# A change to a kernel

A Trainium2 kernel in Tile. Each change is traced through the code before it is run; then its result is given, and at the end why.

## The inputs

From the reference program:

~~~python
D_MODEL = 2048
BATCH = 1
SEQ = 512
DEPTH = 1
DEC_BATCH = 1
DEC_SEQ = 64
PAST_LEN = 512
CHUNK = 64
N_HEADS = 8
HEAD_DIM = 128
ATTN_W = N_HEADS * HEAD_DIM
CONV_GROUPS = 8
CONV_CH = D_MODEL - ATTN_W
CONV_WIDTH = 3
IN_COLS = 3 * ATTN_W + 3 * CONV_CH
D_FF = ((8 * D_MODEL + 3 * 256 - 1) // (3 * 256)) * 256
QBLOCK = 128
EPS = 1e-6
kernel_name = "stick_breaking_shortconv_hybrid_stream_step"
_drawn_inputs = setup_inputs
def setup_inputs(seed: int = 0) -> dict:
    key = jax.random.key(seed)
    ks = jax.random.split(key, 20)
    f32 = jnp.float32
    nrm = lambda k, shape, s: jax.random.normal(k, shape, f32) * s
    return {
        "x_prompt": nrm(ks[0], (BATCH, SEQ, D_MODEL), 1.0),
        "x_sample": nrm(ks[1], (DEC_BATCH, DEC_SEQ, D_MODEL), 1.0),
        "cache_k": nrm(ks[2], (DEPTH, DEC_BATCH, PAST_LEN, N_HEADS, HEAD_DIM), 1.0),
        "cache_v": nrm(ks[3], (DEPTH, DEC_BATCH, PAST_LEN, N_HEADS, HEAD_DIM), 1.0),
        "state_conv": nrm(ks[4], (DEPTH, DEC_BATCH, CONV_WIDTH - 1, CONV_CH), 1.0),
        "g_norm1": 1.0 + nrm(ks[5], (DEPTH, D_MODEL), 0.01),
        "w_in": nrm(ks[6], (DEPTH, D_MODEL, IN_COLS), D_MODEL ** -0.5),
        "g_q": 1.0 + nrm(ks[7], (DEPTH, HEAD_DIM), 0.01),
        "g_k": 1.0 + nrm(ks[8], (DEPTH, HEAD_DIM), 0.01),
        "conv_w": nrm(ks[9], (DEPTH, CONV_WIDTH, CONV_CH), CONV_WIDTH ** -0.5),
        "g_attn_out": 1.0 + nrm(ks[10], (DEPTH, ATTN_W), 0.01),
        "g_conv_out": 1.0 + nrm(ks[11], (DEPTH, CONV_CH), 0.01),
        "w_out": nrm(ks[12], (DEPTH, D_MODEL, D_MODEL), D_MODEL ** -0.5),
        "g_norm2": 1.0 + nrm(ks[13], (DEPTH, D_MODEL), 0.01),
        "w_gate": nrm(ks[14], (DEPTH, D_MODEL, D_FF), D_MODEL ** -0.5),
        "w_up": nrm(ks[15], (DEPTH, D_MODEL, D_FF), D_MODEL ** -0.5),
        "w_down": nrm(ks[16], (DEPTH, D_FF, D_MODEL), D_FF ** -0.5),
    }
def setup_inputs(seed=0):
    import zlib
    import numpy as np
    out = dict(_drawn_inputs(seed))
    spreads = {}
    factors = {'g_norm1': 3.739,
     'g_q': 8.0,
     'g_k': 5.404,
     'g_attn_out': 47.129,
     'g_conv_out': 43.536,
     'g_norm2': 31.593,
     'state_conv': 3.977}
    for name, (base, spread) in spreads.items():
        noise = np.random.default_rng([zlib.crc32(name.encode()), seed]).standard_normal(out[name].shape)
        drawn = base * np.exp(spread * noise) if base else spread * noise
        out[name] = __import__('jax').numpy.asarray(drawn.astype(out[name].dtype))
    for name, factor in factors.items():
        out[name] = (out[name] * factor).astype(out[name].dtype)
    return out
~~~

## The kernel

This version passes the check below. Parts that the changes do not touch are left out, as marked.

~~~python
import heapq
import math
from contextlib import ExitStack
import concourse.bass as bass
import concourse.tile as tile
from concourse import mybir
from concourse.masks import make_identity
from concourse._compat import with_exitstack
F32 = mybir.dt.float32
F32R = mybir.dt.float32r
AF = mybir.ActivationFunctionType
ALU = mybir.AluOpType
PSUM = bass.MemoryType.PSUM
P = 128
TP = 512
TS = 64
T = TP + TS
HALF = T // 2
# ... lines 19 to 23 left out
NG = 8
# ... lines 25 to 31 left out
NP = KD // 2
NFP = NFF // 2
DC = D // 256
# ... lines 35 to 44 left out
def down_calls():
    done, calls, gone = [0] * DC, [], 0
    for d, a, b in DOWN:
        assert done[d] == a and b <= gone + SLOTS
        done[d] = b
        calls.append([p + SLOTS for p in range(gone, min(done)) if p + SLOTS < NFP])
        gone = min(done)
    assert gone == NFP
# ... lines 53 to 80 left out
):
# ... lines 82 to 92 left out
    rpool = ctx.enter_context(tc.tile_pool(name="rpool", bufs=1, side="left"))
    tmp = ctx.enter_context(tc.tile_pool(name="tmp", bufs=2, side="left"))
# ... lines 95 to 98 left out
    acon = tc.alloc_tile_pool(name="acon", bufs=1, side="left")
# ... lines 100 to 121 left out
    UNITS = [(kind, fp, 0, NP) for fp in range(1, NFP) for kind in ("gate", "up")]
# ... lines 123 to 129 left out
        src, nk, ncol = specs[i]
# ... lines 131 to 138 left out
    def weight_parts(raw, hi, lo, a, b, lo_eng):
        nc.scalar.copy(out=hi[:, a:b], in_=raw[:, a:b])
        lo_eng.tensor_tensor(out=lo[:, a:b], in0=raw[:, a:b], in1=hi[:, a:b].bitcast(F32), op=ALU.subtract)
# ... lines 142 to 175 left out
    def split(hi, lo, src, lo_eng=None):
        nc.scalar.copy(out=hi, in_=src)
        (lo_eng or nc.vector).tensor_tensor(out=lo, in0=src, in1=hi.bitcast(F32), op=ALU.subtract)
    def parts(name):
        t = tmp.tile([P, 2, HALF], F32R, tag="hl", name=name)
# ... lines 181 to 201 left out
    nc.vector.tensor_scalar(out=mneg, in0=m01, scalar1=-NEG, scalar2=NEG, op0=ALU.mult, op1=ALU.add)
# ... lines 203 to 207 left out
    nc.vector.tensor_scalar(out=sneg, in0=s01, scalar1=-NEG, scalar2=NEG, op0=ALU.mult, op1=ALU.add)
    ps_z = tc.alloc_tile_pool(name="ps_z", bufs=1, space=PSUM)
    def misc(name):
        return ps_z.tile([P, 512], F32, tag="misc", name=name, bufs=2)
# ... lines 212 to 224 left out
    def turn_vectors():
        ps = misc("ps_vec")
# ... lines 227 to 239 left out
    apool = tc.alloc_tile_pool(name="apool", bufs=1, side="left")
# ... lines 241 to 246 left out
    R1 = rpool.tile([P, T], F32, tag="R", name="R1", bufs=2)
    XCH = ((0, 1), (1, 2), (2, 4), (4, 6), (6, 8), (8, 12), (12, 16))
    SCH = ((0, 4), (4, 8), (8, 16))
    ssx = rpool.tile([P, 5, len(XCH)], F32, name="ssx")
# ... lines 251 to 262 left out
    def turn_samples(c):
        k0, k1 = SCH[c]
        pss = misc(f"psx_s{c}")
# ... lines 266 to 268 left out
    def turn_x(kt, c, k, sc, pss):
        psx = ps_z.tile([P, 512], F32, tag=f"z{kt % 3}", name=f"psx{kt}")
# ... lines 271 to 274 left out
        elif kt < KD - 1:
            st = hpool.tile([P, T], F32, tag="st", name=f"st{kt}", bufs=7)
        else:
            st = rpool.tile([P, T], F32, tag="R", name=f"st{kt}", bufs=2)
# ... lines 279 to 282 left out
        st = st.rearrange("p (i t) -> p i t", i=2)
# ... lines 284 to 288 left out
        nc.vector.scalar_tensor_tensor(out=lo, in0=st, scalar=g1c[:, kt : kt + 1], in1=hi.bitcast(F32),
                                       op0=ALU.mult, op1=ALU.subtract)
    squares = [(c, i) for c in range(len(XCH)) for i in range(4)] + [(c, 4) for c in range(len(SCH))]
    def square(c, i):
        src = xin[c][:, i, :] if i < 4 else xsn[c]
# ... lines 294 to 302 left out
    with tc.manual_schedule(engines={mybir.EngineType.Activation, mybir.EngineType.DVE, mybir.EngineType.SP}):
        raw, raw3, src = weight_raw(0)
# ... lines 305 to 327 left out
        for kt in range(KD + LAG):
# ... lines 329 to 338 left out
            if kt == 0:
                psg = misc("ps_g1")
# ... lines 341 to 349 left out
            if kt == 16:
                nc.vector.tensor_tensor(out=lo1[:, :1024], in0=raws[1][:, :1024], in1=hi1[:, :1024].bitcast(F32),
                                        op=ALU.subtract)
                weight_parts(raws[1], hi1, lo1, 1024, 2048, nc.vector)
            if kt >= 4 and not (kt >= 9 and kt % 2) and kt != 14 and squares and XCH[squares[0][0]][1] <= kt:
                square(*squares.pop(0))
# ... lines 356 to 359 left out
        while squares:
            square(*squares.pop(0))
        nc.sync.dma_start(out=xt_dram[KD - 1], in_=stores[0][1])
        turn_vectors()
        ssr = rpool.tile([P, 5], F32, name="ssr")
        nc.vector.reduce_sum(out=ssr, in_=ssx, axis=mybir.AxisListType.X)
        nc.vector.tensor_scalar(out=ssr, in0=ssr, scalar1=1.0 / D, scalar2=EPS, op0=ALU.mult, op1=ALU.add)
        rst = rpool.tile([P, 5], F32, name="rst")
        nc.gpsimd.tensor_tensor(out=rst, in0=ssr, in1=nhalf, op=ALU.pow)
    def row_scale():
        psr = misc("ps_r1")
        psr2 = misc("ps_r1s")
# ... lines 372 to 378 left out
    def rsqrt_mean(dst, src, n, width, ms=None, t=None):
        if ms is None:
            ms = tmp.tile([P, HALF], F32, tag="ms", name="ms", bufs=1)[:, :width]
            t = tmp.tile([P, HALF], F32, tag="t", name="t", bufs=1)[:, :width]
        y = tmp.tile([P, HALF], F32, tag="y", name="y")[:, :width]
        nc.vector.tensor_scalar(out=ms, in0=src, scalar1=1.0 / n, scalar2=EPS, op0=ALU.mult, op1=ALU.add)
# ... lines 385 to 388 left out
        nc.vector.scalar_tensor_tensor(out=dst, in0=t, scalar=1.5, in1=y, op0=ALU.add, op1=ALU.mult)
    def channel_sums(src_hi, src_lo, a, b, name):
        ps = misc(name)[:, : b - a]
# ... lines 392 to 407 left out
    def project(evac, banks=(None, None), defer=None, then=None):
# ... lines 409 to 411 left out
        for bank, (a, b) in zip(banks, HALVES):
            if bank:
                ps = ps_z.tile([P, 512], F32, tag=bank, name="pjz")[:, :HALF]
# ... lines 415 to 421 left out
    def add_squares(acc, src, first):
        if first:
            nc.scalar.activation(out=acc, in_=src, func=AF.Square)
        else:
            sq = tmp.tile([P, HALF], F32, tag="sq", name="sqm")
            nc.scalar.activation(out=sq, in_=src, func=AF.Square)
            nc.gpsimd.tensor_tensor(out=acc, in0=acc, in1=sq, op=ALU.add)
    turns = {}
    def put_mix(g, i, src, gcol, acc, first):
        turns["mx"] = turns.get("mx", 0) + 1
        if "mx" in bt and turns["mx"] % 3 == 0:
            t = bt["mx"]
        else:
            t = tmp.tile([P, 2, HALF], F32R, tag="hl", name="mx")
        nc.scalar.activation(out=t[:, 0], in_=src, func=AF.Copy, scale=gcol)
        add_squares(acc, src, first)
        nc.vector.scalar_tensor_tensor(out=t[:, 1], in0=src, scalar=gcol, in1=t[:, 0].bitcast(F32),
                                       op0=ALU.mult, op1=ALU.subtract)
        nc.gpsimd.dma_start(out=mix_dram[i, g].rearrange("f p t -> p f t"), in_=t.bitcast(F32))
    def head_forms():
# ... lines 442 to 449 left out
        for k in range(NH // 2):
# ... lines 451 to 457 left out
            def put(f, src, lo_eng):
                t = bt["stage"][:, turn[0] % NP]
# ... lines 460 to 465 left out
            for f, out, a, b in ((5, b11, b12, b11), (7, b12, b12, b22), (6, b22, b22, b11), (4, b21, b21, b22)):
                nc.gpsimd.tensor_tensor(out=out, in0=a, in1=b, op=ALU.subtract)
# ... lines 468 to 470 left out
            if k == 1:
                bt["raw"] = apool.tile([P, 2048], F32, tag="oa", name="raw_c")
# ... lines 473 to 475 left out
    def group_scale(acc, dst, rows_of):
        four = cpool.tile([P, 2, 2, HALF], F32R, tag="uc", name="sqg")
        for i, (a, b) in enumerate(HALVES):
# ... lines 479 to 482 left out
            ms, t = (tmp.tile([P, HALF], F32, tag=tag, name=tag + "g") for tag in ("r", "sq"))
            rsqrt_mean(dst[:, a:b], ss, 8 * P, HALF, ms, t)
            yield rows_of
    acc_a = rpool.tile([P, T], F32, tag="R", name="acc_a", bufs=2)
    def x_sums():
# ... lines 488 to 490 left out
        stt, tt = nc.vector.scalar_tensor_tensor, nc.vector.tensor_tensor
# ... lines 492 to 495 left out
        for j in range(NP):
# ... lines 497 to 502 left out
            stt(out=b11, in0=b12, scalar=ge, in1=b11, op0=ALU.mult, op1=ALU.subtract)
            yield 8
            stt(out=b12, in0=b12, scalar=ge, in1=b22, op0=ALU.mult, op1=ALU.subtract)
# ... lines 506 to 508 left out
            tt(out=b22, in0=b22, in1=b11, op=ALU.subtract)
            yield 8
            stt(out=b21, in0=b21, scalar=go, in1=b22, op0=ALU.mult, op1=ALU.subtract)
# ... lines 512 to 517 left out
    def norm_evac(name, gcol, dst_f, dst_hi, dst_lo, first, after=None):
        E = t1.tile([P, T], F32, tag="E", name=f"E{name}", bufs=2)
        def rest(a, b, sh, sl):
# ... lines 521 to 524 left out
            r = tmp.tile([P, HALF], F32, tag="r", name="r")
# ... lines 526 to 532 left out
        def evac(ps, a, b):
            nc.vector.tensor_tensor(out=E[:, a:b], in0=ps, in1=R1[:, a:b], op=ALU.mult)
            sq = tmp.tile([P, HALF], F32, tag="sq", name="sq")
# ... lines 536 to 540 left out
    def to_tokens(src, name, dst):
        pa = misc(f"{name}a")
# ... lines 543 to 546 left out
        pb = misc(f"{name}b")
        nc.tensor.transpose(pb[:, :P], src[:, T - P : T], ident)
        nc.scalar.copy(out=dst[:, 4, :], in_=pb[:, :P])
    def softplus(dst, ps, scratch):
# ... lines 551 to 553 left out
        nc.vector.scalar_tensor_tensor(out=dst, in0=ps, scalar=0.0, in1=scratch, op0=ALU.max, op1=ALU.add)
    kw = dict(start=False, skip_group_check=True)
    def attend(h, st):
        yield 15 + (9 if h == 0 else 0)
        qf, qh, ql, kf, kh, kl, kcT, cV = (st[n] for n in ("qf", "qh", "ql", "kf", "kh", "kl", "kcT", "cV"))
        z = [ps_z.tile([P, 512], F32, tag=f"z{i}", name=f"z{i}") for i in range(3)]
# ... lines 560 to 573 left out
        for b in (2, 1, 0):
# ... lines 575 to 582 left out
            if b == 2:
                nc.gpsimd.tensor_tensor(out=pb[2][:, P:], in0=pb[2][:, P:], in1=pb[3], op=ALU.add)
# ... lines 585 to 587 left out
            if b == 1:
                nc.gpsimd.tensor_tensor(out=pb[1][:, P:], in0=pb[1][:, P:], in1=pb[2], op=ALU.add)
# ... lines 590 to 592 left out
        zs = misc("zs")
# ... lines 594 to 603 left out
        def weights(b):
            for i in ((2, 3) if b == 2 else (b,)):
                nc.vector.scalar_tensor_tensor(out=zb[i][:, :P], in0=zb[i][:, :P], scalar=0.0, in1=mneg,
                                               op0=ALU.min, op1=ALU.add)
# ... lines 608 to 629 left out
        po = misc("po")
# ... lines 631 to 643 left out
        for b in (2, 1, 0):
            nc.gpsimd.tensor_tensor(out=sums[:, b * TS : (b + 1) * TS], in0=sums[:, (b + 1) * TS : (b + 2) * TS],
                                    in1=sp[:, (b + 1) * TS : (b + 2) * TS], op=ALU.add)
        split(sh, sl, sp)
        yield 18
        cz = misc("cz")
# ... lines 650 to 655 left out
        nc.vector.tensor_tensor(out=ws[:, TS:], in0=cz[:, :320], in1=zc, op=ALU.add)
        nc.vector.scalar_tensor_tensor(out=ws[:, 320:], in0=ws[:, 320:], scalar=0.0, in1=sneg,
                                       op0=ALU.min, op1=ALU.add)
        nc.scalar.activation(out=ws[:, TS:], in_=ws[:, TS:], func=AF.Exp)
        yield 16
        os_ = misc("os")
# ... lines 662 to 668 left out
    def values(h, st, Ev):
# ... lines 670 to 677 left out
        st.update(vtok=vtok, vh=vh, vl=vl)
    def keys_cached(st, lag):
        yield lag
        kc = misc("kc")
# ... lines 682 to 686 left out
        st = {}
# ... lines 688 to 718 left out
    head_mode.close()
    cstate = rpool.tile([P, 2, 2, NG], F32, name="cstate")
    bt = {}
    def open_b():
        pipe.flush()
        t1.release()
        bt["pool"] = bpool = tc.alloc_tile_pool(name="bpool", bufs=1, reuse_waits="tile", side="left")
        bt["stage"] = bpool.tile([P, NP, 2, HALF], F32R, tag="t3", name="hf")
        for q in (1, 2):
            load_sum(q)
        bt["acc"] = acon.tile([P, T], F32, tag="ac", name="acc_c")
        pipe.spawn(head_forms(), 2)
    def load_sum(q):
        t = bt[q] = bt["pool"].tile([P, NP, 2, HALF], F32R, tag=f"t{q}", name=f"xs_t{q}")
        nc.sync.dma_start(out=t.bitcast(F32), in_=xs_dram[q].rearrange("j f p t -> p j f t"))
    def open_units():
        cx = apool.tile([P, 1024 + UW + 2 * HALF], F32, tag="ob", name="cx")
        bt["mx"] = cx[:, 1024 + UW :].rearrange("p (f t) -> p f t", t=HALF).bitcast(F32R)
        bt["s1"] = cx[:, :1024].rearrange("p (j c) -> p j c", c=P)
        bt["c"] = cx[:, 1024 : 1024 + UW - 2]
    uc = cpool.tile([P, UC], F32, tag="uc", name="uc")
    u = uc[:, :UW]
    def taps(g):
        return bt["c"] if g % 2 and g >= STD else uc[:, UW + 4 : 2 * UW + 2]
    def begin_u(g):
        nc.gpsimd.memset(u[:, 0:2], 0.0)
        for r in range(2):
            nc.gpsimd.tensor_copy(u[:, TP + 2 + r : TP + 3 + r], col("st", r * NG + g))
    def put_u(a, b, x, y):
        e = min(b, TP)
        nc.vector.tensor_tensor(out=u[:, a + 2 : e + 2], in0=x[:, : e - a], in1=y[:, : e - a], op=ALU.mult)
        if b > TP:
            nc.vector.tensor_tensor(out=u[:, TP + 4 :], in0=x[:, e - a :], in1=y[:, e - a :], op=ALU.mult)
    def end_u(g):
        nc.gpsimd.tensor_copy(cstate[:, 0, :, g], u[:, TP : TP + 2])
        nc.gpsimd.tensor_copy(cstate[:, 1, :, g], u[:, UW - 2 : UW])
        c = taps(g)
        nc.scalar.activation(out=c, in_=u[:, 0 : UW - 2], func=AF.Copy, scale=col("cw", g))
        for r in (1, 2):
            nc.vector.scalar_tensor_tensor(out=c, in0=u[:, r : UW - 2 + r], scalar=col("cw", r * NG + g), in1=c,
                                           op0=ALU.mult, op1=ALU.add)
    def put_o(g, i, t):
        a, b = HALVES[i]
        c, e = taps(g), min(b, TP)
        nc.vector.tensor_tensor(out=t[:, : e - a], in0=t[:, : e - a], in1=c[:, a:e], op=ALU.mult)
        if b > TP:
            nc.vector.tensor_tensor(out=t[:, e - a :], in0=t[:, e - a :], in1=c[:, TP + 2 :], op=ALU.mult)
        put_mix(g, i, t, col("gc", g), bt["acc"][:, a:b], g == 0)
    def conv_group(g):
        gates = []
        def evac_gc(ps, a, b):
            t = tmp.tile([P, HALF], F32, tag="sq", name="gcr")
            nc.vector.tensor_tensor(out=t, in0=ps, in1=R1[:, a:b], op=ALU.mult)
            nc.vector.tensor_tensor(out=t, in0=t, in1=R1[:, a:b], op=ALU.mult)
            gates.append(t)
        project(evac_gc)
        begin_u(g)
        project(lambda ps, a, b: put_u(a, b, ps, gates[a // HALF]),
                then=(lambda: call_columns(range(2))) if g == STD - 1 else None)
        def evac_gb(ps, a, b):
            if not bt:
                open_b()
            if a == 0:
                end_u(g)
            t = tmp.tile([P, HALF], F32, tag="y", name="gbr")
            nc.vector.tensor_tensor(out=t, in0=ps, in1=R1[:, a:b], op=ALU.mult)
            put_o(g, a // HALF, t)
        if g == STD - 1:
            for p_ in (1, 2):
                conv_prepare(0, p_)
        project(evac_gb)
    CU = [x for g in range(STD, NG, 2) for x in (("u", g), ("u", g + 1), ("b", g))]
    NCU = len(CU)
    CU += [("o", d) for d in range(DC)]
    cstart = [3 * AW + CW, 3 * AW + 2 * CW, 3 * AW, 3 * AW + P]
    cfree, cregion, cst, coper = [], {}, {}, {}
    cwanted = [(n, c) for n in range(NCU) for c in range(2)] + [(n, None) for n in range(NCU, len(CU))]
    cturn = [0]
    def call_columns(gone):
        cfree.extend(gone)
        while cwanted:
            n, c = cwanted[0]
            place = [q for q in cfree if c is not None or q < 2][:1]
            if not place:
                return
            cwanted.pop(0)
            q = place[0]
            cfree.remove(q)
            raw = bt["raw"] if q == 2 else raw_tile["A"][:, q, :]
            if c is None:
                d = CU[n][1]
                nc.sync.dma_start(out=raw.rearrange("p (k c) -> p k c", c=2 * P),
                                  in_=w_out[:AW, 2 * d * P : 2 * (d + 1) * P].rearrange("(k p) c -> p k c", p=P))
                v = raw.rearrange("p (j s h c) -> p j s h c", s=2, h=2, c=P)
                for c in range(2):
                    cregion[n, c] = q, v[:, :, 0, c, :], v[:, :, 1, c, :]
            else:
                c0 = cstart[c + 2 * (CU[n][0] == "b")] + CU[n][1] * P
                nc.sync.dma_start(out=raw.rearrange("p (k c) -> p k c", c=P),
                                  in_=w_in[:, c0 : c0 + P].rearrange("(k p) c -> p k c", p=P))
                v = raw.rearrange("p (j s c) -> p j s c", s=2, c=P)
# ... lines 820 to 848 stand in the diff
                call_columns([q])
    ft = {}
    def conv_frames(n, p_, j):
        if n >= NCU:
            t = ft[p_][:, j]
            return t[:, 0, :], t[:, 1, :]
        if p_ in (5, 6, 7, 4):
            q = {5: 0, 6: 1, 7: 2, 4: 3}[p_]
            t = bt[q][:, j] if q else xt[j][:, 0, 1]
            return t[:, 0, :], t[:, 1, :]
        return x_two(2 * j + (p_ > 1), int(p_ == 3))
    def conv_multiply(ps, n, p_, start):
        whl, m = coper.pop((n, p_)), NP if n < NCU else NH // 2
        for j in range(m):
            xh, xl = conv_frames(n, p_, j)
            for q, (w_, x_) in enumerate(((0, xh), (1, xh), (0, xl))):
                mm(ps, whl[:, w_, j, :], x_, start=(start and j == 0 and q == 0), stop=(j == m - 1 and q == 2),
                   skip_group_check=True)
            pipe.tick()
    def conv_run(n, p_):
        st, (kind, g) = cst[n], CU[n]
        def kept(tag):
            t = tmp.tile([P, HALF], F32, tag=tag, name="part", bufs=None if tag == "r" else 1)
            nc.scalar.copy(out=t, in_=st["y"])
            return t
        def done(c, i, ps, part=None):
            a, b = HALVES[i]
            tag = {(0, 0): "sq", (1, 1): "y"}.get((c, i), "r") if kind == "u" else "y"
            if kind == "o":
                x = x2(2 * g + c)[:, a:b]
                if part is None:
                    nc.scalar.copy(out=x, in_=ps)
                else:
                    nc.vector.tensor_tensor(out=x, in0=ps, in1=part, op=ALU.add)
                return
            t = st[c, i] = tmp.tile([P, HALF], F32, tag=tag, name="cv")
            if part is not None:
                nc.vector.tensor_tensor(out=t, in0=ps, in1=part, op=ALU.add)
                ps = t
            nc.vector.tensor_tensor(out=t, in0=ps, in1=R1[:, a:b], op=ALU.mult)
            if kind == "b":
                put_o(g + c, i, t)
            elif (1 - c, i) in st:
                if i:
                    begin_u(g)
                put_u(a, b, st[0, i], st[1, i])
        if p_ == 1:
            st["y"] = ps_pj.tile([P, HALF], F32, tag="pj", name="psy")
# ... lines 897 to 908 stand in the diff
        elif p_ == 5:
            conv_multiply(st["y"], n, 5, False)
            done(1, 1, st["w"], kept("acc"))
        elif p_ == 3:
            conv_multiply(st["y"], n, 3, False)
            done(0, 1, st["y"])
        else:
            conv_multiply(st["w"], n, 4, False)
            done(1, 0, st["w"], st["u2"])
            if kind == "u":
                end_u(g)
        st["left"] -= 1
        if not st["left"]:
            del cst[n]
    def load_forms(tile_, at, f):
        ft[f] = tile_[:, at : at + NH // 2]
        nc.sync.dma_start(out=ft[f].bitcast(F32), in_=form_dram[f - 1].rearrange("j f p t -> p j f t"))
    def open_out():
        xpool.release()
        bt["y"] = ypool = tc.alloc_tile_pool(name="ypool", bufs=1, reuse_waits="tile", side="right")
        x2t.extend(ypool.tile([P, 2, T], F32, tag=f"y{j}", name=f"x2_{j}") for j in range(NP))
        bt["m"] = tc.alloc_tile_pool(name="mpool", bufs=1, reuse_waits="tile", side="right")
        bt["mc"] = bt["m"].tile([P, 2, NG, 2, HALF], F32R, name="mixc")
        bt["R"] = rpool.tile([P, T], F32, tag="R", name="R_c", bufs=2)
        pipe.spawn(load_rest())
        pipe.spawn(state_out())
        pipe.spawn(group_scale(bt["acc"], bt["R"], 7), 7 * 28)
    def load_rest():
        for i in range(2):
            yield 80
            nc.sync.dma_start(out=bt["mc"][:, i].bitcast(F32), in_=mix_dram[i].rearrange("k f p t -> p k f t"))
    def add_x(d):
        nc.gpsimd.dma_start(out=x2t[d], in_=xt_dram[2 * d : 2 * d + 2].rearrange("k p t -> p k t"), accum_op=ALU.add)
    def state_out():
        yield 6
        pst = misc("ps_state")
        nc.tensor.transpose(pst[:32, :P], cstate.rearrange("p a r g -> p (a r g)"), ident)
        cst = rpool.tile([32, P], F32, name="cst")
        nc.scalar.copy(out=cst, in_=pst[:32, :P])
        nc.sync.dma_start(out=conv_prompt[0, 0].rearrange("r (g c) -> (r g) c", c=P), in_=cst[:16, :])
        nc.sync.dma_start(out=conv_sample[0, 0].rearrange("r (g c) -> (r g) c", c=P), in_=cst[16:, :])
    x2t = []
    def x2(kt):
        return x2t[kt // 2][:, kt % 2, :]
    for g in range(STD):
        conv_group(g)
    for j in range(NP):
        nc.sync.dma_start(out=xt[j][:, 0, 1].bitcast(F32), in_=xs_dram[0, j].rearrange("f p t -> p f t"))
    pipe.flush()
    open_units()
    corder = [(0, 1), (0, 2), (1, 1), (1, 2), (0, 7), (0, 6), (0, 5), (0, 3), (0, 4), (1, 6), (1, 7), (1, 5)]
    for n in range(2, len(CU)):
# ... lines 961 to 986 stand in the diff
            for at, f in enumerate({1: (1, 2), 2: (6, 7), 3: (5, 3)}[q]):
                load_forms(t, 4 * at, f)
            if p_ == 7:
# ... lines 990 to 996 stand in the diff
        if k_ == len(corder) - 4:
            split_weight(nc.vector)
    turn_mode.close()
    ypool, mpool, mc, R_c = (bt[n] for n in ("y", "m", "mc", "R"))
    def out_proj(two, R, after=None):
        for c in range(D // 256):
            whi, wlo = next_weight()
            for j in range(2):
                kt = 2 * c + j
                for i, (a, b) in enumerate(HALVES):
                    ps = ps_pj.tile([P, HALF], F32, tag="pj", name="pjo")
                    product(ps, whi, wlo, slice(j * P, (j + 1) * P), two, 8, i)
                    t = tmp.tile([P, HALF], F32, tag="r", name="po")
                    nc.vector.tensor_tensor(out=t, in0=ps, in1=R[:, a:b], op=ALU.mult)
                    nc.vector.tensor_tensor(out=x2(kt)[:, a:b], in0=t, in1=x2(kt)[:, a:b], op=ALU.add)
                if after:
                    after(kt)
    pipe.flush()
    bt["pool"].release()
    cpool.release()
    apool.release()
    acon.release()
    h2pool = tc.alloc_tile_pool(name="h2pool", bufs=1, reuse_waits="tile", side="left")
    SB = 2 * FORMS
    h2s = [h2pool.tile([P, n * SB, HALF], F32R, tag=f"s{n}", name=f"h2_s{n}") for n in (2, 1)]
    h2z = h2pool.tile([P, 3 * KD - 3 * SB, HALF], F32R, tag="z", name="h2_z")
    places = [h2s[0][:, q, :] for q in range(2 * SB)] + [h2z[:, q, :] for q in range(6)]
    places += [h2s[1][:, q, :] for q in range(SB)]
    h2a = [(places[2 * k], places[2 * k + 1]) for k in range(KD)]
    b22s = [(places[2 * k], places[2 * k + 1]) for k in range(KD, KD + NP)]
# ... lines 1027 to 1033 stand in the diff
        return b22s[kt // 2] if kt % 2 else (b12h[:, kt // 2, :], b12l[:, kt // 2, :])
    def after_b2(kt):
        for i, (a, b) in enumerate(HALVES):
            hi, lo = h2(kt, i)
            src = x2(kt)[:, a:b]
            nc.scalar.activation(out=hi, in_=src, func=AF.Copy, scale=col("g2", kt))
            nc.vector.scalar_tensor_tensor(out=lo, in0=src, scalar=col("g2", kt), in1=hi.bitcast(F32),
                                           op0=ALU.mult, op1=ALU.subtract)
            if kt == 0:
                nc.scalar.activation(out=acc2[i], in_=src, func=AF.Square)
            else:
                sq = tmp.tile([P, HALF], F32, tag="sq", name="sq2")
                nc.scalar.activation(out=sq, in_=src, func=AF.Square)
                nc.gpsimd.tensor_tensor(out=acc2[i], in0=acc2[i], in1=sq, op=ALU.add)
        if kt % 4 == 3:
            m = kt // 4
            for k in (4 * m, 4 * m + 2):
                nc.sync.dma_start(out=x2_dram[k : k + 2].rearrange("k p t -> p k t"), in_=x2t[k // 2])
    out_proj(lambda k, i: (mc[:, i, k, 0, :], mc[:, i, k, 1, :]), R_c, after_b2)
    R2 = rpool.tile([P, T], F32, tag="R", name="R2", bufs=2)
    parts2 = []
    for i in range(2):
        sh, sl = parts("sq2")
        split(sh, sl, acc2[i])
        parts2.append((sh, sl))
    def row_scale2():
        for i, (a, b) in enumerate(HALVES):
            ss = channel_sums(*parts2[i], a, b, "ss2")
            rsqrt_mean(R2[:, a:b], ss, D, HALF)
    mpool.release()
    tpool = tc.alloc_tile_pool(name="tpool", bufs=1, reuse_waits="tile", side="right")
    t12 = tpool.tile([P, 2, NP - 1, 2, HALF], F32R, name="t12")
    t12z = tpool.tile([P, 2, 2, HALF], F32R, tag="t12z", name="t12z")
    t34 = []
    def frame_sum(p_, j, f):
        q = {5: 0, 6: 1, 7: 0, 4: 1}[p_]
        return t34[j][:, q, f, :] if p_ in (7, 4) else t12[:, q, j, f, :] if j < NP - 1 else t12z[:, q, f, :]
    turn = [0]
    def ps_tile(name):
        turn[0] += 1
        if turn[0] % 2:
            return ps_pj.tile([P, HALF], F32, tag="pj", name=name)
        return ps_z.tile([P, 512], F32, tag=f"z{turn[0] // 2 % 3}", name=name)[:, :HALF]
    def frame_sums():
        for j in range(NP):
            ev, od = x2(2 * j), x2(2 * j + 1)
            ge, go = col("g2", 2 * j), col("g2", 2 * j + 1)
            b11 = tmp.tile([P, HALF], F32, tag="ms", name="b11", bufs=1)
            b22 = tmp.tile([P, HALF], F32, tag="t", name="b22", bufs=1)
            nc.scalar.activation(out=b11, in_=ev[:, :HALF], func=AF.Copy, scale=ge)
            nc.scalar.activation(out=b22, in_=od[:, HALF:], func=AF.Copy, scale=go)
            ta = b12pool.tile([P, 2, HALF], F32, tag="ta", name="ta")
            tb = b12pool.tile([P, 2, HALF], F32, tag="tb", name="tb")
            t1, t2, t3, t4 = ta[:, 0], ta[:, 1], tb[:, 0], tb[:, 1]
            nc.vector.scalar_tensor_tensor(out=t1, in0=ev[:, HALF:], scalar=ge, in1=b11, op0=ALU.mult, op1=ALU.subtract)
            nc.vector.tensor_tensor(out=t2, in0=b22, in1=t1, op=ALU.subtract)
            nc.vector.scalar_tensor_tensor(out=t3, in0=ev[:, HALF:], scalar=ge, in1=b22, op0=ALU.mult, op1=ALU.subtract)
            nc.vector.scalar_tensor_tensor(out=t4, in0=od[:, :HALF], scalar=go, in1=t2, op0=ALU.mult, op1=ALU.subtract)
            two = t12[:, :, j] if j < NP - 1 else t12z
            split(two[:, :, 0, :], two[:, :, 1, :], ta)
            t34.append(ypool.tile([P, 2, 2, HALF], F32R, tag=f"y{j}", name=f"t34_{j}"))
            split(t34[j][:, :, 0, :], t34[j][:, :, 1, :], tb)
            yield 9
# ... lines 1097 to 1105 stand in the diff
        q = nc.gpsimd if fp == NFP - 1 else nc.sync
        q.dma_start(out=hid_dram[fp][2 * n - 2 : 2 * n].rearrange("f p t -> p f t"), in_=t.bitcast(F32))
    def put_forms(fp, c, i):
        h = hid[fp]
        def both(a, b, out, op=ALU.subtract):
            nc.vector.tensor_tensor(out=out, in0=a, in1=b, op=op)
        def last_forms():
            yield 12
            h["t1"] = h[0, 0]
            both(h[0, 1], h[0, 0], h["t1"])
            put_form(fp, 5, h["t1"])
            yield 6
            both(h[0, 1], h[1, 1], h[0, 1])
            put_form(fp, 7, h[0, 1])
            yield 6
            both(h[1, 1], h["t1"], h[1, 1])
            put_form(fp, 6, h[1, 1])
            yield 6
            put_form(fp, 2, h[1, 0])
            yield 6
            both(h[1, 0], h[1, 1], h[1, 0])
            put_form(fp, 4, h[1, 0])
            del hid[fp]
        if fp == NFP - 1 and (c, i) in ((0, 1), (1, 0)):
            if i:
                pipe.spawn(last_forms())
            return
        if (c, i) != (0, 1):
            put_form(fp, {(0, 0): 1, (1, 0): 2, (1, 1): 3}[c, i], h[c, i])
        if "t1" not in h and (0, 0) in h and (0, 1) in h:
            h["t1"] = h[0, 0]
            both(h[0, 1], h[0, 0], h["t1"])
            put_form(fp, 5, h["t1"])
        if "t2" not in h and "t1" in h and (1, 1) in h:
            both(h[0, 1], h[1, 1], h[0, 1])
            put_form(fp, 7, h[0, 1])
            h["t2"] = h[1, 1]
            both(h[1, 1], h["t1"], h["t2"])
            put_form(fp, 6, h["t2"])
        if "t2" in h and (1, 0) in h:
            both(h[1, 0], h["t2"], h[1, 0])
            put_form(fp, 4, h[1, 0])
            del hid[fp]
    def finish(kind, fp, c, i, ps, part=None):
        a, b = HALVES[i]
        if kind == "gate":
            s = gates[c, i] = tmp.tile([P, HALF], F32, tag="r" if i else "y", name="gs")
        else:
            s = tmp.tile([P, HALF], F32, tag="sq", name="ut") if c == i else h2pool.tile([P, HALF], F32, tag="hx", name="ux", bufs=2)
        if part is None:
            nc.vector.tensor_tensor(out=s, in0=ps, in1=R2[:, a:b], op=ALU.mult)
        else:
            nc.vector.tensor_tensor(out=s, in0=ps, in1=part, op=ALU.add)
            nc.vector.tensor_tensor(out=s, in0=s, in1=R2[:, a:b], op=ALU.mult)
        if kind == "gate":
            nc.scalar.activation(out=s, in_=s, func=AF.Silu)
            return
        nc.vector.tensor_tensor(out=s, in0=s, in1=gates.pop((c, i)), op=ALU.mult)
        hid.setdefault(fp, {})[c, i] = s
        put_forms(fp, c, i)
    def wide(kind, hold=None):
        pss = {}
        for kk in range(2):
            whi, wlo = next_weight()
            for i, j in ((1, 0), (1, 1), (0, 0), (0, 1)):
                if kk == 0:
                    pss[j, i] = ps_tile("pw")
                for k in range(8):
                    xh, xl = h2(8 * kk + k, i)
                    for n, (w_, x_) in enumerate(((whi, xh), (wlo, xh), (whi, xl))):
                        mm(pss[j, i], w_[:, k, j * P : (j + 1) * P], x_,
                           start=(kk == 0 and k == 0 and n == 0), stop=(kk == 1 and k == 7 and n == 2))
                    pipe.tick()
                if kk == 1:
                    finish(kind, 0, j, i, pss[j, i])
            if hold and kk == 0:
                hold()
    region = {}
    free = []
    wanted = [(0, 0), (1, 0), (0, 1), (1, 1)] + [(n, c) for n in range(2, NGU) for c in range(2)]
# ... lines 1186 to 1195 left out
    def load_columns(gone=(), one=False):
        free.extend(gone)
        while wanted and room(*wanted[0]) and (one or not hold):
            n, c = wanted.pop(0)
# ... lines 1200 to 1222 left out
    b12pool.release()
    w2pool = tc.alloc_tile_pool(name="w2pool", bufs=1, reuse_waits="tile", side="left")
# ... lines 1225 to 1253 left out
    def weight_sums(n):
        st, m, tt = unit[n], UNITS[n][3], nc.vector.tensor_tensor
        st["a21"], st["a22"] = (region[n, 1][0][:, :, q, :] for q in range(2))
        st["s1"] = w2pool.tile([P, NP, P], F32, tag="s1", name="s1")[:, :m]
        tt(out=st["s1"], in0=st["a21"], in1=st["a22"], op=ALU.add)
        yield
        tt(out=st["a21"], in0=st["a21"], in1=st["a11"], op=ALU.subtract)
        yield
        tt(out=st["a11"], in0=st["s1"], in1=st["a11"], op=ALU.subtract)
        yield 6
        tt(out=st["a12"], in0=st["a12"], in1=st["a11"], op=ALU.subtract)
        yield 3
    summing = []
    def prepare(n, p_):
        st = unit.setdefault(n, {"summed": -1})
        m = UNITS[n][3]
        if p_ == 1:
            st["a11"], st["a12"] = (region[n, 0][0][:, :, q, :] for q in range(2))
# ... lines 1272 to 1277 left out
        src = {1: "a11", 2: "a12", 3: "a12", 4: "a22", 5: "s1", 6: "a11", 7: "a21"}[p_]
# ... lines 1279 to 1282 left out
        if n >= NGU:
            if p_ == 1:
                summing.append(n)
            if summing and p_ != 2:
# ... lines 1287 to 1289 left out
                if unit[k]["summed"] == 3:
                    summing.pop(0)
        if p_ in (3, 4):
            st["gone"] = st.get("gone", 0) + 1
            if n < NGU:
                load_columns(region.pop((n, p_ - 3))[1])
            elif st["gone"] == 2:
                load_columns(region.pop((n, 0))[1])
    def one_sum(n):
        st = unit[n]
# ... lines 1300 to 1302 left out
    def multiply(ps, n, p_, start):
        whl, xs_ = operand.pop((n, p_)), frames(n, p_)
# ... lines 1305 to 1309 left out
    def run(n, p_):
        st = unit[n]
        kind, fp = UNITS[n][:2]
        def kept(tag):
            t = tmp.tile([P, HALF], F32, tag=tag, name="part", bufs=1)
            nc.scalar.copy(out=t, in_=st["y"])
            return t
        def done(c, i, ps, part=None):
            if kind != "down":
                finish(kind, fp, c, i, ps, part)
            elif n in last:
                store_y(n, c, i)
        def add(c, i, ps, part=None):
            if kind != "down":
                return
            if n in first:
                if part is not None:
                    nc.vector.tensor_tensor(out=acc[fp, c, i], in0=ps, in1=part, op=ALU.add)
                else:
                    nc.scalar.copy(out=acc[fp, c, i], in_=ps)
                return
            if ps is not None:
                nc.vector.tensor_tensor(out=acc[fp, c, i], in0=ps, in1=acc[fp, c, i], op=ALU.add)
            if part is not None:
                nc.gpsimd.tensor_tensor(out=acc[fp, c, i], in0=acc[fp, c, i], in1=part, op=ALU.add)
        if kind == "down" and p_ == 1 and n in first:
            take_blocks(fp)
        later = n not in first
        if p_ == 1:
            st["y"] = ps_pj.tile([P, HALF], F32, tag="pj", name="psy")
            multiply(st["y"], n, 1, True)
            st["p1"] = kept("ms")
        elif p_ == 2:
            x = ps_z.tile([P, 512], F32, tag="z0", name="psx2")[:, :HALF]
            multiply(x, n, 2, True)
            add(0, 0, x, st["p1"])
            done(0, 0, x, st["p1"])
        elif p_ == 6:
            multiply(st["y"], n, 6, False)
            st["u2"] = kept("ms" if n == NGU - 1 else "t")
            if later:
                add(1, 0, None, st["u2"])
        elif p_ == 7:
            st["w"] = ps_z.tile([P, 512], F32, tag=f"z{n % 2 + 1}", name="psw")[:, :HALF]
            multiply(st["w"], n, 7, True)
            if later:
                add(1, 1, st["w"])
        elif p_ == 5:
            multiply(st["y"], n, 5, False)
            u4 = kept("acc")
            add(1, 1, None if later else st["w"], u4)
            done(1, 1, st["w"], u4)
        elif p_ == 3:
            multiply(st["y"], n, 3, False)
            add(0, 1, st["y"])
            done(0, 1, st["y"])
        else:
            multiply(st["w"], n, 4, False)
            add(1, 0, st["w"], None if later else st["u2"])
            done(1, 0, st["w"], st["u2"])
# ... lines 1370 to 1378 left out
    def take_blocks(d):
# ... lines 1380 to 1384 left out
        elif d < 3:
            t = down["t"] if d == 1 else ypool.tile([P, 4, HALF], F32, tag=f"y{NP - 1}", name=f"acc{d}")
            two = [t[:, 0:2, :], t[:, 2:4, :]]
        elif d < 6:
            four = [pool.tile([P, HALF], F32, tag=tag, name=f"acc{d}", bufs=2)
                    for pool, tag in (((tmp, "y"), (tmp, "r")) if d == 4 else ((tmp, "sq"), (h2pool, "hx")))
# ... lines 1391 to 1394 left out
        else:
            pool, tag = (tmp, "hl") if d == 6 else (rpool, "R")
# ... lines 1397 to 1410 left out
    def add_residual(d):
        for c in range(2):
            for i, (a, b) in enumerate(HALVES):
                nc.gpsimd.dma_start(out=acc[d, c, i], in_=x2_dram[2 * d + c][:, a:b], accum_op=ALU.add)
# ... lines 1415 to 1428 left out
    def store_y(n, c, i):
        d = UNITS[n][1]
        src, cs, f0 = acc[d, c, i], slice((2 * d + c) * P, (2 * d + c + 1) * P), HALVES[i][0]
# ... lines 1432 to 1444 left out
        elif (d, c) in one:
            rest = both[d, c].rearrange("p i t -> p (i t)")[:, 2 * P : 2 * P + 2 * r], 2 * P
        one[d, c] = i
        def work():
            yield 4 if quick else 9
            po = misc("pot")[:, : 3 * P]
# ... lines 1451 to 1476 left out
    for k_ in range(AHEAD):
        prepare(*order[k_])
    for k_, (n, p_) in enumerate(order):
# ... lines 1480 to 1485 left out
        if k_ + AHEAD < len(order):
            prepare(*order[k_ + AHEAD])
# ... lines 1488 to 1497 left out
        if n >= NGU:
            pairs += calls[n - NGU] if p_ == 4 else ()
            since += UNITS[n][3]
            if pairs and since >= PACE:
                load_pair(pairs.pop(0))
# ... lines 1503 to 1508 left out
    mode.close()
# ... lines 1510 to 1513 left out
    ps_z.release()
# ... lines 1515 to 1539 left out
~~~

## The check

Each version is built for the chip and then run in the instruction-level simulator with its race detector on. The run must end, and the outputs must be finite and agree with the reference within bounds. A version can fail by a data race, a semaphore race, a deadlock, NaN or inf, wrong values, a read of memory that it has not written, or a refusal by the build. The simulator fills memory that was never written with NaN and refuses most reads of bytes that still belong to an earlier tile. Tile gives a tile its slot at its first write; tiles of one tag take their slots in the order in which the code first writes them, while other ready work may be reordered; a deadlock over slots is found when the kernel is built.

## Change 1, to the kernel above

~~~diff
--- before.py
+++ after.py
@@ -820,29 +820,39 @@
                 cregion[n, c] = q, v[:, :, 0, :], v[:, :, 1, :]
     def conv_prepare(n, p_):
         st, tt, m = cst.setdefault(n, {"left": 7, "gone": []}), nc.vector.tensor_tensor, NP if n < NCU else NH // 2
-        gone = st["gone"]
-        first_sum = p_ in (6, 7) and 6 not in gone and 7 not in gone
+        gone, early = st["gone"], n < NCU
+        first_sum = early and p_ in (6, 7) and 6 not in gone and 7 not in gone
         if p_ == 1:
             _, st["a11"], st["a12"] = cregion[n, 0]
-        if first_sum:
+            st["at"] = {p: st[s] for p, s in ((1, "a11"), (2, "a12"))}
+        at = st["at"]
+        if first_sum or not early and p_ == 6:
             _, st["a21"], st["a22"] = cregion[n, 1]
-            st["s2"] = bt["s1"][:, :m]
-            tt(out=st["a21"], in0=st["a21"], in1=st["a11"], op=ALU.subtract)
-            if p_ == 6:
-                tt(out=st["s2"], in0=st["a21"], in1=st["a22"], op=ALU.add)
-        src = st[{1: "a11", 2: "a12", 3: "s2", 4: "a22", 5: "a21", 6: "s2", 7: "a21"}[p_]]
+            a11, a12, a21, a22 = (st[s] for s in ("a11", "a12", "a21", "a22"))
+            own = bt["s1"] if early else bt["s1"][:, n % 2 * m : (n % 2 + 1) * m]
+            at.update({3: own, 4: a22, 5: a21, 6: own, 7: a21} if early else {3: a12, 4: a22, 5: own, 6: a11, 7: a21})
+            if not early:
+                tt(out=own, in0=a21, in1=a22, op=ALU.add)
+            tt(out=a21, in0=a21, in1=a11, op=ALU.subtract)
+            if not early:
+                tt(out=a11, in0=own, in1=a11, op=ALU.subtract)
+            elif p_ == 6:
+                tt(out=own, in0=a21, in1=a22, op=ALU.add)
+        if not early and p_ == 3:
+            tt(out=at[3], in0=at[3], in1=at[6], op=ALU.subtract)
+        src = at[p_]
         cturn[0] += 1
         whl = wpool.tile([P, 2, NP, P], F32R, tag=("whi", "wlo")[cturn[0] % 2], name="whl")[:, :, :m]
         coper[n, p_] = whl
         nc.scalar.copy(out=whl[:, 0], in_=src)
         if first_sum and p_ == 7:
-            tt(out=st["s2"], in0=st["a21"], in1=st["a22"], op=ALU.add)
+            tt(out=at[6], in0=at[7], in1=at[4], op=ALU.add)
         tt(out=whl[:, 1], in0=src, in1=whl[:, 0].bitcast(F32), op=ALU.subtract)
         gone.append(p_)
-        if p_ in (6, 7) and not first_sum:
-            tt(out=st["a21"], in0=st["s2"], in1=st["a11"], op=ALU.add)
-            tt(out=st["s2"], in0=st["a12"], in1=st["s2"], op=ALU.subtract)
-        if p_ == 4 or p_ in (2, 6, 7) and all(q in gone for q in (2, 6, 7)):
+        if early and p_ in (6, 7) and not first_sum:
+            tt(out=at[5], in0=at[6], in1=st["a11"], op=ALU.add)
+            tt(out=at[3], in0=st["a12"], in1=at[6], op=ALU.subtract)
+        if p_ == 4 or (p_ in (2, 6, 7) and all(q in gone for q in (2, 6, 7)) if early else p_ == 3):
             c = int(p_ == 4)
             q = cregion.pop((n, c))[0]
             if n < NCU or (n, 1 - c) not in cregion:
@@ -897,12 +907,12 @@
             conv_multiply(st["y"], n, 1, True)
             st["p1"] = kept("r" if n == NCU else "ms")
         elif p_ == 2:
-            x = ps_z.tile([P, 512], F32, tag="z0", name="psx2")[:, :HALF]
+            x = (misc("psx3") if n == NCU else ps_z.tile([P, 512], F32, tag="z0", name="psx2"))[:, :HALF]
             conv_multiply(x, n, 2, True)
             done(0, 0, x, st["p1"])
         elif p_ == 6:
             conv_multiply(st["y"], n, 6, False)
-            st["u2"] = kept("t")
+            st["u2"] = kept("r" if n == NCU + 1 else "t")
         elif p_ == 7:
             st["w"] = ps_z.tile([P, 512], F32, tag=f"z{n % 2 + 1}", name="psw")[:, :HALF]
             conv_multiply(st["w"], n, 7, True)
@@ -961,26 +971,28 @@
         if n == NCU - 1:
             corder += [(n, 1), (n - 1, 3), (n - 1, 4), (n, 6), (n, 7), (n, 5), (n, 2), (n, 4), (n, 3)]
         elif n == NCU:
-            corder += [(n, 1), (n, 2), (n + 1, 1), (n + 1, 2), (n, 6), (n, 7), (n, 5), (n, 3), (n, 4)]
-            corder += [(n + 1, 6), (n + 1, 7), (n + 1, 5)]
+            corder += [(n + q, p_) for a in ((1, 2), (6, 7)) for q in range(2) for p_ in a]
+            corder += [(n, 5), (n + 1, 5), (n, 4), (n, 3), (n + 1, 4), (n + 1, 3)]
         elif n == NCU + 1:
             pass
+        elif n == NCU + 2:
+            corder += [(n, p_) for p_ in (1, 2, 6, 7, 5)]
         else:
             corder += [(n, 1), (n - 1, 3), (n - 1, 4), (n, 2), (n, 6), (n, 7), (n, 5)]
     corder += [(len(CU) - 1, 3), (len(CU) - 1, 4)]
     start_mode = ExitStack()
     start_mode.enter_context(tc.manual_schedule(engines={mybir.EngineType.Activation, mybir.EngineType.DVE}))
     conv_prepare(1, 1)
-    begin = [(), (3, 4), (5,), (6, 7), (8,), (), (9,), (10,), (11, 12)]
+    begin = [(), (3, 4), (5,), (6, 7), (8,), (), (9,), (10, 11), (12,)]
     turn_mode = ExitStack()
     for k_, (n, p_) in enumerate(corder):
         if (n, p_) == (NCU - 1, 1):
             turn_mode.enter_context(tc.manual_schedule(engines={mybir.EngineType.SP}))
+        if k_ == len(begin) - 1:
+            start_mode.close()
         conv_run(n, p_)
         for q in begin[k_] if k_ < len(begin) else range(k_ + 4, min(k_ + 5, len(corder))):
             conv_prepare(*corder[q])
-        if k_ == len(begin) - 1:
-            start_mode.close()
         if n == NCU - 1 and p_ in (6, 7, 4):
             q = {6: 1, 7: 2, 4: 3}[p_]
             t = bt["pool"].tile([P, NH, 2, HALF], F32R, tag=f"t{q}", name=f"forms{q}")
@@ -990,7 +1002,7 @@
                 load_forms(apool.tile([P, NH // 2, 2, HALF], F32R, tag="oa", name="forms0"), 0, 4)
         if (n, p_) == (NCU - 1, 3):
             open_out()
-        if n >= NCU and p_ == 4:
+        if n >= NCU and p_ == (3 if n < NCU + 2 else 4):
             add_x(n - NCU)
         if k_ in (len(corder) - 10, len(corder) - 5):
             load_weight()
@@ -1027,7 +1039,8 @@
     b12pool = tc.alloc_tile_pool(name="b12pool", bufs=1, reuse_waits="tile", side="left")
     b12h = b12pool.tile([P, NP, HALF], F32R, name="b12h")
     b12l = b12pool.tile([P, NP, HALF], F32R, name="b12l")
-    acc2 = [b12pool.tile([P, HALF], F32, name=f"acc2_{i}") for i in range(2)]
+    acc2t = b12pool.tile([P, 2, HALF], F32, tag="acc2", name="acc2")
+    acc2 = [acc2t[:, i, :] for i in range(2)]
     def h2(kt, i):
         if i == 0:
             return h2a[kt]
@@ -1097,9 +1110,15 @@
     gates = {}
     hid = {}
     spare = []
+    stage0 = [lambda: tmp.tile([P, 2, HALF], F32R, tag="hl", name="form"),
+              lambda: rpool.tile([P, 2, HALF], F32R, tag="R", name="form_R", bufs=2),
+              lambda: tmp.tile([P, 2, HALF], F32R, tag="hl", name="form"),
+              lambda: b12pool.tile([P, 2, HALF], F32R, tag="acc2", name="form_b")]
     def put_form(fp, n, src):
         if fp == NFP - 1 and n > 3:
             t = spare.pop(0)()
+        elif fp == 0 and stage0:
+            t = stage0.pop(0)()
         else:
             t = tmp.tile([P, 2, HALF], F32R, tag="hl", name="form")
         split(t[:, 0], t[:, 1], src)
~~~

### Trace

**Step 1. The diff, in order.**
- `conv_prepare`: the seven left factors move into a dict `at`. For "o" units (n ≥ NCU) sums are made in place in the raw region and in half of `bt["s1"]`, and region release moves to products 3 and 4.
- `conv_run`: unit NCU's product 2 uses a `misc` bank instead of `z0`; unit NCU+1 keeps `u2` in tag "r".
- `corder`: units NCU and NCU+1 are interleaved, NCU+2 gets five entries.
- `begin`: operand 11 is prepared one run earlier; `start_mode.close()` moves ahead of run 8.
- `add_x`: fires after product 3 for two units.
- `acc2`: two tiles become one of tag "acc2".
- `put_form`: four staging tiles for fp 0, in "hl", "R" and "acc2".

**Step 2. Early units.** Does the dict give the old factors? When 6 comes first: a21 becomes a21−a11, own = a21+a22, and src is own. Then 7 copies a21, and the second of the pair does `tt(out=at[5], in0=at[6], in1=st["a11"], op=ALU.add)` and own = a12−own. With 7 first, own is written after the copy, and 6 reads it. `at[1]` and `at[2]` are set at p_ == 1, and `at.update` leaves them. `bt["s1"]` has 1024/128 = 8 slices, equal to NP. The same values result.

**Step 3. "o" units.** Here 1 = a11, 2 = a12, 5 = a21+a22 (S1), 7 = a21−a11, 6 = S1−a11 (S2), 3 = a12−S2. The old code formed S2 as (a21−a11)+a22, S1 as S2+a11 and 3 as a12−S2: algebraically equal. Order of destruction: a11 is overwritten when 6 is prepared, after 1; a12 when 3 is prepared, after 2. In every new `corder` run 1 and 2 precede 6, and 6 precedes 7, 5, 3. `at[3]` needs `at[6]`, which is a11, not touched again.

The halves: m = NH//2 with a raw of 2048 columns; `w_out` rows AW = 1024 give 8 row tiles, so j = 4. `bt["s1"][:, n % 2 * m : (n % 2 + 1) * m]` gives slices 0:4 or 4:8. Unit n+2 rewrites its half at its own 6, prepared after (n,5). The last early unit holds `at[3]` in the full buffer; (NCU−1,3) is prepared before (NCU,6). Nothing is overwritten too soon. All operands are fp32 SBUF at partition 0, and in-place ones have identical patterns.

**Step 4. Do regions come free in time?** "o" units take only q < 2, one region each. The condition parses as p_ == 4, or p_ == 3 for "o". Unit NCU: 4 pops (n,1) while (n,0) remains, so there is no call; 3 pops (n,0) and `call_columns([q])` fetches NCU+2. That precedes prepare(NCU+2,1), so the `cregion` lookup finds its key. NCU+1's product 3 brings NCU+3. From there (n−1,3),(n−1,4) follow (n,1), so NCU+4 is fetched inside NCU+3's seven entries. NCU+1 is first needed at the third place of its group, as before, after NCU−1 has prepared 2 and 4 and given its regions back. The DMA overwrites a region only after tracked reads of it.

**Step 5. Completeness of `corder`.** NCU and NCU+1: 1,2 / 1,2 / 6,7 / 6,7 / 5 / 5 / 4,3 / 4,3, seven each. NCU+2: 1,2,6,7,5, with 3,4 inside NCU+3's list. The last unit gets 3,4 at the end. The sum 14+5 equals the old 12+7, so `len(corder) - 10`, `- 5` and `- 4` land on the same tail.

**Step 6. Accumulators and banks.** Unit NCU: y takes 1, 6, 5, 3; w takes 7, then 4. `done(1, 1, st["w"], kept("acc"))` reads w at 5, before 4 adds to it, and 3 comes after `kept("acc")`. So outputs are 1+2, 1+6+5+7, 1+6+7+4 and 1+6+5+3, as before. w sits in z1 or z2 by n%2, so two units in flight differ. NCU−1's w shares one with NCU+1 and ended at its product 4. NCU+2's w comes after (NCU,4). y: two "pj" tiles live, as in the old interleaving. `misc` has bufs=2; psx3 takes one, and `ps_state`, seven ticks after `open_out` and so inside run (NCU,2), takes the other. Neither waits for the other.

**Step 7. Kept tiles.** NCU's p1 is in "r" until (NCU,2). NCU+1's p1 is in "ms" until its 2. NCU's u2 holds "t" (bufs=1) from 6 to 4; had NCU+1 also used "t", its copy would wait on (NCU,4), which stands behind it. The line `kept("r" if n == NCU + 1 else "t")` avoids that. "r" has two buffers, tmp's default. `group_scale` also writes "r", but it is spawned with 7 * 28 = 196 and runs tick 4 times each: about run 49 of 56. "acc" is written and read within one run. No cycle appears.

**Step 8. `add_x`.** The accumulating DMA needs all four blocks of `x2t[d]` written. NCU and NCU+1 end with 3; NCU+2 onward end with 4. The test `3 if n < NCU + 2 else 4` picks the last in each case.

**Step 9. `begin` and manual mode.** After run 3 operands 4,5,6,7 are outstanding, so four are already held. After run 7 the new list leaves 8,9,10,11, again four. Index 11, (1,5), needs `at[5]` from (1,7), index 10, prepared just before. Index 12 follows run 8, so it takes operand 8's slot. Preparations keep index order, so tags still alternate. Closing the manual mode before run 8 frees ACT and DVE ordering; dependencies are still tracked, and slot order follows the code.

**Step 10. `acc2` and `stage0`.** `wide` finishes (0,1),(1,1),(0,0),(1,0) as (c,i). Forms come as 3 (hl), 1 (R), 5 (hl), 7 (acc2), then 6, 2, 4 in hl. The R tile is 2·288·4 = 2304 bytes, the same as [P, T]. R's two slots hold R2 and R_c; R_c is last read in `out_proj`, so form_R takes that slot while R2 stays. The acc2 tile's last readers are the `split(sh, sl, acc2[i])` calls, before any form. Is `b12pool` still open? `wide` reads `b12h` through `h2(…, 1)`, and the release is printed after it; the calls of `wide` themselves are left out. acc2 holds the same bytes as the two old tiles.

Later "R" tiles in `take_blocks` follow form_R, whose only reader is its DMA; that blocks nothing permanently.

**Step 11. Weighing.** No fault was met. The riskiest new access is the in-place overwrite of a11 and a12 in the raw region, closed by `corder` placing 1 and 2 before 6, and 6 before 3. Residual doubt lies in slot waits around the reordered units and the unseen lines. The forecast is that the version passes.

Verdict before the run: it passes the check (chance of passing: 82 in 100).

### Result

The version passed the check. It also gave the right result on a Trainium2 chip.

## Why change 1 passed

A near version read memory that it had not written, or went out of bounds:

~~~text
RuntimeError: Attempt to read data for sbuf tensor x2_0_8269 (id: 776) accessed memory that's potentially conflicting with
  - x_4_128 (line 236, id: 20)
~~~

From that version to this one:

~~~diff
--- before.py
+++ after.py
@@ -1003,5 +1003,5 @@
         if (n, p_) == (NCU - 1, 3):
             open_out()
-        if n >= NCU and p_ == 4:
+        if n >= NCU and p_ == (3 if n < NCU + 2 else 4):
             add_x(n - NCU)
         if k_ in (len(corder) - 10, len(corder) - 5):
~~~

The change finishes output units NCU and NCU+1 in the order 4, then 3: `(n, 5), (n + 1, 5), (n, 4), (n, 3), (n + 1, 4), (n + 1, 3)`. Product 4 writes block (1,0) of `x2t[d]` and product 3 writes block (0,1). `add_x(d)` is a DMA with `accum_op=ALU.add` over the whole tile, and the Trainium skill's DMA page says an accumulate reads its destination. So all four blocks must have been written before it.

`p_ == (3 if n < NCU + 2 else 4)` places it after the last block. For these two units that is product 3; from NCU+2 on, where 3 precedes 4, it is product 4.

The near version differs only there and calls `add_x` after product 4 for every unit. For `x2_0`, the columns of block (0,1) are then unwritten. The tile already had its slot from the earlier blocks, in `ypool`, allocated after `xpool.release()`, so those bytes still belonged to an old tile. The message names `x2_0` against `x_4`. That the unwritten block is (0,1) follows from the code, since the message gives no columns.

By the code, product 3's later `nc.scalar.copy(out=x, in_=ps)` would also overwrite that block and lose its residual (not run).

The trace in hindsight. The forecast was right. Step 8 decided it: `add_x` needs "all four blocks of `x2t[d]` written", with 3 last for two units and 4 last afterwards, exactly the condition the near version lacks. One remark in step 10 is false, without effect on the verdict: the DMA is not the only reader of form_R, since the subtraction in `split` also reads its first half (`in1=hi.bitcast(F32)`). Recounted: 14+5 equals 12+7 entries; 196/4 gives run 49 of 56; forms come as 3, 1, 5, 7, 6, 2, 4; a 2·288·4 tile is 2304 bytes. Step 9's slot for operand 12 rests on the left-out depth of `wpool`, and step 10 on the unprinted calls of `wide`. The pass settles the doubt over slot waits, and the chip run gave the right result. Step 11 ranked the in-place overwrite of a11 and a12 as riskiest, although the near failure lay in step 8's place.

To carry over. When a reorder swaps which product finishes a tile, check that an accumulating DMA over the whole tile is triggered by the new last write, unit by unit, because it reads its destination.
